# A change to a kernel

A Trainium2 kernel in raw Bass. Each change is traced through the code before it is run; then its result is given, and at the end why.

## The inputs

From the reference program:

~~~python
D_MODEL = 1024
BATCH = 1
SEQ = 512
DEPTH = 1
N_MIXERS = 2
N_ATTN_LAYERS = (DEPTH + N_MIXERS - 1) // N_MIXERS
N_FOURIER_LAYERS = DEPTH // N_MIXERS
N_DIFF_HEADS = 8
DIFF_HEAD_DIM = D_MODEL // N_DIFF_HEADS // 2
DIFF_V_DIM = 2 * DIFF_HEAD_DIM
Q_BLOCK = 128
N_FOURIER_GROUPS = 4
FOURIER_GROUP_DIM = D_MODEL // N_FOURIER_GROUPS
N_EXPERT_GROUPS = 4
EXPERTS_PER_GROUP = 4
N_EXPERTS = N_EXPERT_GROUPS * EXPERTS_PER_GROUP
EXPERT_TOP_K = 2
D_EXPERT = D_MODEL // 2
N_ADA = 6
ADA_INIT_SCALE = 0.5
EPS = 1e-6
DEPTH_2 = 2
N_ATTN_HEADS = 8
HEAD_DIM = D_MODEL // 16
ATTN_DIM = N_ATTN_HEADS * HEAD_DIM
FORGET_BIAS_MEAN = 3.0
POOL_WINDOWS = (2, 4, 8, 16)
N_POOL_GROUPS = len(POOL_WINDOWS)
POOL_GROUP_DIM = D_MODEL // 8
POOL_DIM = N_POOL_GROUPS * POOL_GROUP_DIM
EVEN_IN_DIM = 3 * ATTN_DIM + N_ATTN_HEADS + POOL_DIM
EVEN_MIX_DIM = ATTN_DIM + POOL_DIM
CONV_DIM = D_MODEL
CONV_WIDTH = 31
D_FF = 2816
FFN_CONV_WIDTH = 3
N_EVEN = (DEPTH_2 + 1) // 2
def setup_inputs(seed=0):
    out = dict(first_inputs(seed))
    for name, value in second_inputs(seed + 1).items():
        if name != "x":
            out[name + "_2"] = value
    return out
def setup_inputs(seed=0):
    import zlib
    import numpy as np
    out = dict(_drawn_inputs(seed))
    spreads = {}
    factors = {'norm_mix': 5.969,
     'norm_ffn': 4.306,
     'attn_lam_q1': 200.0,
     'attn_lam_k1': 53.16,
     'attn_lam_q2': 8.0,
     'attn_lam_k2': 8.0,
     'attn_subln': 6.316,
     'router_group_b': 8.0,
     'router_expert_b': 8.0,
     'even_q_norm_g_2': 6.118,
     'even_k_norm_g_2': 4.964,
     'odd_dw_b_2': 3.254,
     'odd_ln_b_2': 6.627,
     'ffn_conv_b_2': 3.172}
    for name, (base, spread) in spreads.items():
        noise = np.random.default_rng([zlib.crc32(name.encode()), seed]).standard_normal(out[name].shape)
        drawn = base * np.exp(spread * noise) if base else spread * noise
        out[name] = __import__('jax').numpy.asarray(drawn.astype(out[name].dtype))
    for name, factor in factors.items():
        out[name] = (out[name] * factor).astype(out[name].dtype)
    return out
~~~

## The kernel

This version passes the check below. Parts that the changes do not touch are left out, as marked.

~~~python
from contextlib import ExitStack
import concourse.bass as bass
from concourse import mybir
F32 = mybir.dt.float32
F32R = mybir.dt.float32r
I32 = mybir.dt.int32
U32 = mybir.dt.uint32
ALU = mybir.AluOpType
ACT = mybir.ActivationFunctionType
AX = mybir.AxisListType
P = 128
T = 512
NT = T // P
D = 1024
KC = D // P
H = 8
DH = 64
NE = 16
NG = 4
# ... lines 20 to 22 left out
FC = FF // P
WIN = (2, 4, 8, 16)
TAPS = 31
# ... lines 26 to 28 left out
PARTS_M = 6
AHEAD_M = 4
FIELDS = 5
# ... lines 32 to 40 left out
BIG = 1e30
# ... lines 42 to 52 left out
LAST_TAPS = TAPS - SHIFTS * LAST_SETS
# ... lines 54 to 82 left out
class Stream:
# ... lines 84 to 86 left out
        self.before = before
# ... lines 88 to 101 left out
    def split_lo(self, dve, i, c):
        s = c % SLOTS
        dve.wait_ge(self.hi_done, i * SLOTS + (c + 1))
        dve.tensor_tensor(self.lo[:, s, :], self.raw[:, s, :], self.hi[:, s, :].bitcast(F32),
                          ALU.subtract).then_inc(self.lo_done, 1)
# ... lines 107 to 113 left out
class ExpertStream:
# ... lines 115 to 125 left out
        loaded, before = self.loaded[c % RING]
# ... lines 127 to 129 left out
    def split_lo(self, dve, base, c):
        dve.wait_ge(self.hi_done, base + (c + 1))
        dve.tensor_tensor(self.lo[c % PARTS_M], self.ring[:, c % RING], self.hi[c % PARTS_M].bitcast(F32),
                          ALU.subtract).then_inc(self.lo_done, 1)
# ... lines 134 to 139 left out
def build(nc, a, out):
    ctx = ExitStack()
    with ctx:
        def sb(name, shape, dt=F32, stack=ctx):
            return stack.enter_context(nc.sbuf_tensor(name, shape, dt))
# ... lines 145 to 154 left out
        w_hi = sb("w_hi", [P, SLOTS, 1024], F32R)
        w_lo = sb("w_lo", [P, SLOTS, 1024], F32R)
# ... lines 157 to 163 stand in the diff
            pos_first = sb("pos_first", [P, P], stack=st)[:, 0:NT]
        sb("tmp_at", [P, 4, T])
# ... lines 166 to 173 left out
        std, rstd = junk[:, 0], junk[:, 1]
        w_r = sb("w_r", [P, KC, NG + NE])
        rounds = sb("rounds", [P, 1], I32)
        rounds_f = sb("rounds_f", [P, 4])
        iota_r = sb("iota_r", [P, P])
# ... lines 179 to 193 left out
        r4 = o_roots[:].rearrange("p a t h -> p (a t h)")[:, 0:12 * NT].rearrange("p (a t) -> p a t", t=NT)
# ... lines 195 to 244 left out
        with ExitStack() as st:
            with ExitStack() as st2:
                sb("h_tok_at", [P, KC * T], stack=st2)
                h_tok = sb("h_tok", [P, NT, D], stack=st2)
# ... lines 249 to 252 left out
            e_hi = sb("e_hi", [P, KC, P], F32R, stack=st)
            e_lo = sb("e_lo", [P, KC, P], F32R, stack=st)
# ... lines 255 to 263 left out
            onehot = sb("onehot", [P, 2, NT, P], F32R, stack=st)
            lg = sb("lg", [P, NT, NG + NE], stack=st)
            r44 = sb("r44", [P, 8, NT, 4], stack=st)
            r16 = sb("r16", [P, 3, NT, NE], stack=st)
            pos = sb("pos", [P, 2, NT], stack=st)
            gates = sb("gates", [P, 2, NT], stack=st)
            gate_parts = sb("gate_parts", [P, 2, 2 * NT], F32R, stack=st)
            numbers = sb("numbers", [P, 2, 2, NT], stack=st)
            slot_table = sb("slot_table", [P, NE, FIELDS], stack=st)
            slot_gate = sb("slot_gate", [P, NE], stack=st)
            slot_rows_f = sb("slot_rows_f", [P, 2, NE], stack=st)
            slot_rows = sb("slot_rows", [P, 2, NE], U32, stack=st)
            slot_late = sb("slot_late", [P, LATE * NT], stack=st)
# ... lines 277 to 283 stand in the diff
            r_tok = e_y0[:, 12 * (NG + NE):12 * (NG + NE) + NT]
# ... lines 285 to 288 left out
        s_dram = nc.dram_tensor("s_dram", (1, D), F32, kind="Internal").ap()
        y_dram = nc.dram_tensor("y_dram", (2 * T + LATE, D), F32, kind="Internal").ap()
        c_dram = nc.dram_tensor("c_dram", (H, T), F32, kind="Internal").ap()
        ps = ctx.enter_context(nc.psum_tensor("ps", [P, 8, T], F32))
        SSQ, RB = 7, 6
        def o_bank(h):
            return SSQ if h < 5 or h == H - 1 else h - 5
        def s_bank(g):
            return 0 if g >= CARRY else g % 2 * 2
# ... lines 298 to 301 left out
        def square_at(j):
            return tmp[:, j] if j < 4 else prod[:, j - 4]
# ... lines 304 to 307 left out
        def turned_at(t):
            return (0, 2, 4, 0)[t]
# ... lines 310 to 316 left out
        def C(name, i=0, w=None):
            s = CONST[name]
            return const[:, s] if w is None else const[:, s.start + i:s.start + i + w]
# ... lines 320 to 329 left out
        in_const, in_x, in_x1, in_param, in_c = sems("in_const in_x in_x1 in_param in_c")
# ... lines 331 to 334 left out
        sm = ExpertStream(sem, a["w_m"], ring, [w_hi[:, s] for s in range(SLOTS)] + [m_hi[:, s] for s in range(PARTS_M - SLOTS)],
# ... lines 336 to 350 left out
        h_turned, h_tok_done, shift_done, h_stored, router_mm = sems("h_turned h_tok_done shift_done h_stored router_mm")
        wr_step, bias_mm, gain_diag_done, shift_in, std_split = sems("wr_step bias_mm gain_diag_done shift_in std_split")
# ... lines 353 to 358 stand in the diff
        y_evicted, scattered, y_free, y_added, y_turned = sems("y_evicted scattered y_free y_added y_turned")
        y_loaded = in_ada
        late_step, late_hi_done, late_lo_done = lam_step, std_split, route_sel
# ... lines 362 to 383 left out
        def shifted_rows(p, g, first, sets):
            n = SHIFTS * (sets - 1) + T
            rows = glu[32 * g:32 * (g + 1), p, first:first + n]
# ... lines 387 to 389 left out
        def _(sp):
# ... lines 391 to 439 left out
            n_rounds = sp.value_load(rounds[0:1, 0:1], min_val=1, max_val=NT)
# ... lines 441 to 498 left out
        def _(act):
# ... lines 500 to 533 left out
            def hi_parts(at, bias=None, after={}):
                for k in range(KC):
                    act.wait_ge(t_done, at + k + 1)
                    if bias is None:
                        ins = act.activation(h_hi[:, k], tmp[:, k % 4], ACT.Copy)
                    else:
                        ins = act.activation(h_hi[:, k], tmp[:, k % 4], ACT.Identity, bias=bias(k))
# ... lines 541 to 579 left out
            def evict_qk(c, bank):
                h, key = (c - KC) // 2, c % 2
# ... lines 582 to 647 left out
            def gain_diagonals():
                act.wait_ge(mod_done, KC + 1)
                for k in range(KC):
# ... lines 651 to 663 stand in the diff
                act.wait_ge(h_turned, t + 1)
                act.activation(h_tok[:, t].rearrange("p (b c) -> p b c", b=2), ps[:, turned_at(t):turned_at(t) + 2], ACT.Copy,
                               scale=r_tok[:, t:t + 1]).then_inc(h_tok_done, 1)
                if t < 2:
                    act.wait_ge(route_sel, t + 1)
                    act.activation((r44[:, 1], r4[:, 9])[t], (r44[:, 0], r4[:, 8])[t], ACT.Exp).then_inc(route_exp, 1)
            act.sem_inc(silu_done, 1)
            act.sem_inc(y_evicted, 1)
            act.wait_ge(rounds_done, 1)
            n_rounds = act.value_load(rounds[0:1, 0:1], min_val=1, max_val=NT)
            def expert_tokens_hi(n):
                act.wait_ge(e_turned, n + 3)
                act.activation(e_hi[:].rearrange("p (b k) c -> p b (k c)", b=2), ps[:, 0:2], ACT.Copy).then_inc(e_hi_done, 1)
            def gate_silu(base, c, n):
                sm.multiplied(act, base, c)
                act.wait_ge(hid_done, n + 1)
                act.activation(e_silu[:], ps[:, 2], ACT.Silu).then_inc(silu_done, 1)
            def hidden_hi(n):
                act.wait_ge(hid_turned, n + 2)
                act.activation(hid_hi[:].rearrange("p f c -> p (f c)"), ps[:, 4], ACT.Copy).then_inc(hid_hi_done, 1)
            def evict_y(base, c, n, s):
                sm.multiplied(act, base, c)
                act.wait_ge(y_free, n + 1)
                act.activation(e_y[s][:].rearrange("p (b c) -> p b c", b=2), ps[:, 5:7], ACT.Copy).then_inc(y_evicted, 1)
# ... lines 688 to 701 left out
            with act.Fori(0, n_rounds) as r:
                base, lap = r * (12 * NE), r * NE
                for c in range(AHEAD_M):
                    sm.split_hi(act, base, lap, c)
                    if c == 1:
                        act.wait_ge(first_turned, r + 2)
                        act.activation(e_hi[:, 0:KC // 2].rearrange("p k c -> p (k c)"), ps[:, 0], ACT.Copy).then_inc(first_hi, 1)
                act.wait_ge(e_turned, r * NE + 3)
                act.activation(e_hi[:, KC // 2:].rearrange("p k c -> p (k c)"), ps[:, 1], ACT.Copy).then_inc(e_hi_done, 1)
                for c in range(8):
                    sm.split_hi(act, base, lap, c + AHEAD_M)
                    if c == 5:
                        gate_silu(base, 3, r * NE)
                expert_tokens_hi(r * NE + 1)
# ... lines 716 to 721 left out
            act.wait_ge(y_evicted, n_rounds * NE + 1)
            for j in range(LATE):
                act.activation(late_hi[:, j], e_y[j][:], ACT.Copy).then_inc(late_hi_done, 1)
# ... lines 725 to 728 left out
            act.activation(std, rms_t[:, 0], ACT.Sqrt, bias=C("eps2"), scale=1.0 / D).then_inc(std_done, 1)
            act.activation(rms_t[:, 1], ps[:, SSQ, 0:P], ACT.Sqrt, bias=C("eps"), scale=1.0 / D).then_inc(std_done, 1)
            act.sem_inc(sq_done, KC)
            act.wait_ge(w2_in, 32)
            act.activation(wf_hi[:], w_f[:], ACT.Copy).then_inc(wf_hi_done, 1)
# ... lines 734 to 833 left out
            def ffn_act(f, n, t_at, i0, c0):
                rms_std(n)
                sb_.split_hi(act, i0, c0 + AHEAD)
                def up(it, first):
                    for c in range(SLOTS):
# ... lines 839 to 843 left out
                        act.activation(tmp[:, c], ps[:, c], ACT.Identity,
                                       scale=PR_at("ffn_w", it, 6, 3 * p + (f * 2 + val) * 3 * FC + 2),
# ... lines 846 to 918 left out
        def _(pe):
# ... lines 920 to 1024 left out
            def values(g):
# ... lines 1026 to 1060 left out
            def turn_scaled(k, t):
                return pe.matmul(ps[:, turned_at(t) + k // 4, k % 4 * P:(k % 4 + 1) * P], x[:, k, t * P:(t + 1) * P],
                                 gain_diag[k], start=(k % 4 == 0), stop=False, skip_group_check=True)
# ... lines 1064 to 1102 left out
            for m in range(2, KC):
# ... lines 1104 to 1106 left out
                for k in range(KC):
# ... lines 1108 to 1112 left out
                    if m == 4 and k == 3:
                        pe.wait_ge(in_param, 48)
                        pe.wait_ge(wr_step, 4)
                        pe.wait_ge(gain_diag_done, KC)
# ... lines 1117 to 1126 left out
            pe.wait_ge(x_new, KC)
            logits(KC - 1)
# ... lines 1129 to 1150 stand in the diff
            pe.wait_ge(route_sel, 3)
            pe.matmul(ps[:, RB, 0:NT * NE], C("before"), r16[:, 0], start=True, stop=False, skip_group_check=True)
            for d in range(1, NT + 1):
# ... lines 1154 to 1160 stand in the diff
            def slots_of(made):
                pe.wait_ge(onehot_done, made)
                for b in range(2 * NT):
                    last = pe.matmul(ps[:, SSQ, 0:NE * FIELDS], onehot[:, b // NT, b % NT],
# ... lines 1165 to 1171 stand in the diff
                for k in range(KC):
                    last = pe.transpose(ps[:, k // 4, k % 4 * P:(k % 4 + 1) * P], e_x[s][:, k * P:(k + 1) * P], C("ident"))
# ... lines 1174 to 1189 stand in the diff
                        pe.wait_ge(e_lo_done, second_half)
                    sm.ready(pe, base, c0 + b)
                    for j in range(2):
                        hi, lo = sm.parts(c0 + b, j, FE)
                        k = 2 * b + j
                        pe.matmul(ps[:, bank], e_hi[:, k], hi, start=(k == 0), stop=False, skip_group_check=True)
                        pe.matmul(ps[:, bank], e_lo[:, k], hi, start=False, stop=False, skip_group_check=True)
                        last = pe.matmul(ps[:, bank], e_hi[:, k], lo, start=False, stop=(k == KC - 1), skip_group_check=True)
                    last.then_inc(sm.used, 1)
# ... lines 1199 to 1204 left out
            def expert_down(base, c0, n):
                pe.wait_ge(hid_lo_done, n + 2)
                pe.wait_ge(y_evicted, n + 1)
# ... lines 1208 to 1227 left out
            pe.sem_inc(sm.used, PARTS_M)
            pe.sem_inc(e_turned, 2)
            pe.sem_inc(hid_turned, 1)
            pe.wait_ge(rounds_done, 1)
            n_rounds = pe.value_load(rounds[0:1, 0:1], min_val=1, max_val=NT)
            with pe.Fori(0, n_rounds) as r:
                n = r * NE
                gather_first(r)
                pe.wait_ge(first_lo, r + 5)
                pe.wait_ge(silu_done, n + 1)
# ... lines 1238 to 1241 left out
                with pe.Fori(0, NE // 2 - 1) as m:
                    pe.wait_ge(e_lo_done, r * NE + m * 2 + 3)
                    expert_pe(r, m * 2 + 1, r * (NE // 2 - 1) + m, 1)
                    pe.wait_ge(e_lo_done, r * NE + m * 2 + 4)
                    expert_pe(r, m * 2 + 2, r * (NE // 2) + m + 1, 0)
                pe.wait_ge(e_lo_done, r * NE + (NE + 1))
                expert_pe(r, NE - 1, 0, 1)
# ... lines 1249 to 1255 stand in the diff
            pe.wait_ge(y_added, NT)
            for k in LAST_FIRST:
                for t in range(NT):
                    pe.matmul(ps[:, k, t * P:(t + 1) * P], y_tok[:, 0, t, k * P:(k + 1) * P], C("ident"), start=(t == 0),
# ... lines 1260 to 1573 left out
        def _(dve):
# ... lines 1575 to 1720 left out
            sa.split_lo(dve, 6, SLOTS - 1)
            dve.wait_ge(in_param, 48)
            dve.wait_ge(late_done, 2 * KC)
            dve.tensor_tensor(wr_part, w_r[:], mod[:, 3 * KC:4 * KC].unsqueeze(2).broadcast_to([P, KC, NG + NE]), ALU.mult)\
# ... lines 1725 to 1732 stand in the diff
                    if m < 7:
                        late_column(6 + LAM_STEPSS // 2 + n + (3 * m if m < 2 else 2 * m + 2))
# ... lines 1735 to 1737 left out
                if m == 2:
# ... lines 1739 to 1742 left out
                    dve.tensor_tensor(w_r[:], w_r[:], scale2[:].unsqueeze(2).broadcast_to([P, KC, NG + NE]), ALU.mult)\
                       .then_inc(wr_step, 1)
                sa.multiplied(dve, 6, m)
                dve.scalar_tensor_tensor(out=x[:, m], in0=ps[:, p_bank(m)], scalar=mod[:, 2 * KC + m:2 * KC + m + 1],
# ... lines 1747 to 1767 stand in the diff
                return tok_table[:, :, :, at:at + 2].rearrange("p b e f -> p f b e")
            def for_both(values):
                return values.unsqueeze(3).broadcast_to([P, 2, 2 * NT, NE])
            chosen_twice = chosen.unsqueeze(1).broadcast_to([P, 2, 2 * NT, NE])
            for n in range(3):
                link(dve.tensor_copy(numbers[:, n // 2, n % 2], C("tok")))
            link(dve.tensor_scalar(numbers[:, 1, 1], C("tok"), float(T), None, ALU.add))
# ... lines 1775 to 1780 stand in the diff
            dve.wait_ge(router_mm, 1)
# ... lines 1782 to 1804 stand in the diff
            link(dve.reciprocal(gates[:, 0], r4[:, 10]))
            link(dve.tensor_tensor(gates[:, 1], gates[:, 0], r4[:, 9], ALU.mult))
            gate = gates[:].rearrange("p n t -> p (n t)")
# ... lines 1808 to 1836 stand in the diff
                                  e_hi[:].bitcast(F32).rearrange("p (b k) c -> p b (k c)", b=2), ALU.subtract)\
                   .then_inc(e_lo_done, 1)
            def hidden_lo(n):
                dve.wait_ge(hid_hi_done, n + 1)
                dve.tensor_tensor(hid_lo[:].rearrange("p f c -> p (f c)"), ps[:, 4],
                                  hid_hi[:].bitcast(F32).rearrange("p f c -> p (f c)"), ALU.subtract).then_inc(hid_lo_done, 1)
            def hidden(base, c, n, e):
                dve.wait_ge(silu_done, n + 2)
# ... lines 1845 to 1862 left out
            dve.sem_inc(hid_done, 1)
            dve.sem_inc(hid_lo_done, 1)
            dve.sem_inc(e_lo_done, 1)
            dve.wait_ge(rounds_done, 1)
# ... lines 1867 to 1872 stand in the diff
                dve.wait_ge(slot_idx, r * 3 + 1)
                dve.scalar_tensor_tensor(out=slot_rows_f[:], in0=over(slot_table[:, :, 2], 1, [P, 2, NE]), scalar=-4096.0,
                                         in1=slot_table[:, :, 0:2].rearrange("p e f -> p f e"), op0=ALU.mult, op1=ALU.add)\
                   .then_inc(slot_idx, 1)
# ... lines 1877 to 1887 stand in the diff
                                  e_hi[:, KC // 2:].bitcast(F32).rearrange("p k c -> p (k c)"), ALU.subtract).then_inc(e_lo_done, 1)
                sm.split_lo(dve, base, 3)
                for c in range(4, 8 + AHEAD_M):
                    sm.split_lo(dve, base, c)
# ... lines 1892 to 1897 left out
                dve.tensor_scalar(iota_r[:], iota_r[:], float(P), None, ALU.add).then_inc(iota_done, 1)
                dve.wait_ge(iota_done, r + 2)
                first_wanted()
                slots_wanted()
            dve.wait_ge(sm.lo_done, n_rounds * (12 * NE) + RING)
            dve.sem_inc(sb_.lo_done, SLOTS)
# ... lines 1904 to 1906 left out
            dve.wait_ge(y_loaded[NT - 1], 16 + 32)
            dve.wait_ge(y_added, NT - 1)
            dve.tensor_tensor(y_tok[:, 0, NT - 1], y_tok[:, 0, NT - 1], y_tok[:, 1, NT - 1], ALU.add).then_inc(y_added, 1)
            dve.wait_ge(late_step, 5 + NT)
            dve.wait_ge(slots_done, n_rounds + 1)
            for j in range(LATE):
                dve.tensor_tensor(onehot[:, j], over(token_at[:, j], 2, [P, NT, P]), over(C("iota"), 1, [P, NT, P]),
                                  ALU.is_equal).then_inc(late_lo_done, 1)
            for j in range(LATE):
                dve.wait_ge(late_hi_done, NT + j + 1)
                dve.tensor_tensor(late_lo[:, j], e_y[j][:], late_hi[:, j].bitcast(F32), ALU.subtract).then_inc(late_lo_done, 1)
            gain = over(PR("norm_final"), 2, [P, KC, 32])
            dve.tensor_tensor(gain_sq, gain, gain, ALU.mult)
            for n, k in enumerate(LAST_FIRST):
# ... lines 1921 to 1923 left out
            sb_.split_lo(dve, 0, 0)
            dve.tensor_tensor(gain_e[:], PR("norm_final"), PR("even_norm"), ALU.mult)
            dve.wait_ge(sq_free, 4 + KC * 4)
            dve.tensor_scalar(rms_t[:, 3], ps[:, SSQ, 0:P], C("eps"), None, ALU.mult).then_inc(rms_step, 1)
            dve.wait_ge(rms_step, 1)
            dve.tensor_tensor(rms_t[:, 0], ps[:, SSQ, P:2 * P], rms_t[:, 3], ALU.add).then_inc(rms_step, 1)
            dve.wait_ge(std_done, 3)
            dve.reciprocal(rstd, std).then_inc(rstd_done, 1)
# ... lines 1932 to 1934 left out
            dve.tensor_tensor(wf_lo[:], w_f[:], wf_hi[:].bitcast(F32), ALU.subtract).then_inc(wf_done, 1)
# ... lines 1936 to 1945 left out
            dve.tensor_copy(sel[0:H, 0], const[0:H, CONST["ident"].start:CONST["ident"].start + 1].broadcast_to([H, P]))\
# ... lines 1947 to 2155 left out
            def last_taps():
# ... lines 2157 to 2159 left out
                for n in range(LAST_TAPS):
                    j = TAPS - LAST_TAPS + n
                    src, w, acc = glu[:, p, j:j + T], PR("dw_w", q * TAPS + j, 1), fresh[n % 2]
                    if n >= 2:
                        dve.wait_ge(dve_tap, before + n - 1)
                        ins = dve.scalar_tensor_tensor(out=conv[:, q] if n == LAST_TAPS - 1 else acc, in0=src, scalar=w, in1=acc,
                                                       op0=ALU.mult, op1=ALU.add)
                    elif n:
                        ins = dve.tensor_scalar(acc, src, w, None, ALU.mult)
                    else:
                        ins = dve.tensor_scalar(acc, src, w, PR("dw_b", q, 1), ALU.mult, ALU.add)
# ... lines 2171 to 2222 left out
            for k in range(KC):
# ... lines 2224 to 2230 left out
                if k == 1:
                    dve.wait_ge(hhi_done, 5 * KC + NG + 1)
                    dve.tensor_tensor(c_lo[:, 0], act_out[:, 0], c_hi[:, 0].bitcast(F32), ALU.subtract).then_inc(hlo_done, 1)
# ... lines 2234 to 2237 left out
        def _(pool):
            def settle(slot):
                return pool.tensor_tensor(pool_carrier[:, slot:slot + 1], C("one"), C("one"), ALU.mult)
            def add_squares(n):
                total = squares_of(n)
                for j in range(1, SUMMED):
# ... lines 2244 to 2246 left out
                    pool.tensor_tensor(total, tmp[:, 0] if j == 1 else total, tmp[:, j % 4], ALU.add).then_inc(sq_free, 2 if j == 1 else 1)
            pool.wait_ge(ada_step, 2 * 6)
            pool.memset(o[:, NT - 1], 0.0).then_inc(zeroed, 1)
# ... lines 2250 to 2256 stand in the diff
            pool.wait_ge(h_tok_done, NT)
            pool.memset(e_y[0][:], 0.0).then_inc(zeroed, 1)
# ... lines 2259 to 2271 left out
            def scatter(r, e, s, copied):
                pool.tensor_copy(dst_e[:, s:s + 1], column(slot_dst, e)).then_inc(idx_ready, 1)
                pool.wait_ge(idx_ready, copied)
                pool.wait_ge(y_evicted, r * NE + e + 2)
# ... lines 2276 to 2434 left out
    for name, key in (("ada_b", "ada_b"), ("norm_mix", "norm_mix"), ("norm_ffn", "norm_ffn"),
                      ("norm_final", "norm_final"), ("subln", "attn_subln"), ("even_norm", "even_norm_g_2"),
                      ("pool_scale", "even_pool_scale_2"), ("odd_norm", "odd_norm_g_2"), ("dw_b", "odd_dw_b_2"),
                      ("ln_g", "odd_ln_g_2"), ("ln_b", "odd_ln_b_2"), ("ffn_norm", "ffn_norm_g_2"),
                      ("ffn_b", "ffn_conv_b_2")):
# ... lines 2440 to 2476 left out
~~~

## The check

Each version is built for the chip and then run in the instruction-level simulator with its race detector on. The run must end, and the outputs must be finite and agree with the reference within bounds. A version can fail by a data race, a semaphore race, a deadlock, NaN or inf, wrong values, a read of memory that it has not written, or a refusal by the build. The simulator fills memory that was never written with NaN and refuses most reads of bytes that still belong to an earlier tile.

## Change 1, to the kernel above

~~~diff
--- before.py
+++ after.py
@@ -157,7 +157,7 @@
         with ExitStack() as st:
             tmp = sb("tmp", [P, 4, T], stack=st)
         with ExitStack() as st:
-            sb("first_of_at", [P, T], stack=st)
+            std_parts = sb("std_parts", [P, NT, P], F32R, stack=st)
             first_of = sb("first_of", [P, NT, P], F32R, stack=st)
             tok_table = sb("tok_table", [P, 2 * NT, NE, FIELDS], F32R, stack=st)
             pos_of = sb("pos_of", [P, 2, NT, NE], stack=st)
@@ -277,7 +277,9 @@
             dst_late = sb("dst_late", [P, LATE], U32, stack=st)
             slot_src, slot_dst = slot_rows[:, 0], slot_rows[:, 1]
             shift_read, shift_rows = e_x[1], e_y[1]
-            std_of = tmp[:, 0].rearrange("p (t c) -> p t c", t=NT)
+            row_kind = slot_table[:, 0:2].rearrange("p e f -> p (e f)")
+            hi_rows, lo_rows, with_hi = row_kind[:, 4:6], row_kind[:, 6:8], row_kind[:, 8:10]
+            std_lo_row, shift_lo_row = lo_rows[:, 1:2], lo_rows[:, 0:1]
             token_at = slot_late[:, 0:LATE * NT].rearrange("p (e t) -> p e t", e=LATE)
             late_hi, late_lo = m_hi, m_lo
             router_c = e_y0[:, 10 * (NG + NE):11 * (NG + NE)]
@@ -353,6 +355,8 @@
         route, route_sel, route_exp, rounds_done = sems("route route_sel route_exp rounds_done")
         onehot_done, slots_done, slot_idx, iota_done, idx_ready = sems("onehot_done slots_done slot_idx iota_done idx_ready")
         first_turned, first_hi, first_lo = lam_mm, bias_mm, wr_step
+        rows_known, std_hi_done, row_parts = route, shift_in, gain_diag_done
+        ROW_STEPS = 5
         e_turned, e_hi_done, e_lo_done = sems("e_turned e_hi_done e_lo_done")
         silu_done, hid_done, hid_turned, hid_hi_done, hid_lo_done = sems(
             "silu_done hid_done hid_turned hid_hi_done hid_lo_done")
@@ -651,13 +655,16 @@
                     act.activation(gain_diag[k], C("ident"), ACT.Copy, scale=scale2[:, k:k + 1]).then_inc(gain_diag_done, 1)
             def shift_by_chunks():
                 act.wait_ge(shift_in, 32)
-                act.activation(shift_rows[:].rearrange("q (k p) -> q k p", k=KC), shift_read[:].rearrange("q (p k) -> q k p", k=KC),
-                               ACT.Copy).then_inc(shift_done, 1)
+                act.wait_ge(rows_known, ROW_STEPS)
+                by_chunks = shift_read[:].rearrange("q (p k) -> q k p", k=KC)
+                act.activation(e_hi[:], by_chunks, ACT.Copy).then_inc(shift_done, 1)
+                act.activation(shift_rows[:].rearrange("q (k p) -> q k p", k=KC), by_chunks, ACT.Copy, scale=shift_lo_row)\
+                   .then_inc(shift_done, 1)
             split_and_square(sa, 6, 0, KC - AHEAD, 1, 0, 2, {3: gain_diagonals, 6: shift_by_chunks})
             rms_std(1)
             act.wait_ge(std_done, 2)
-            for t in range(NT):
-                act.activation(std_of[:, t], std, ACT.Copy, scale=C("pick", t * P, 1)).then_inc(std_split, 1)
+            act.activation(std_parts[:, 0], std, ACT.Copy).then_inc(std_hi_done, 1)
+            act.activation(rstd, std, ACT.Copy, scale=std_lo_row).then_inc(std_hi_done, 1)
             act.activation(scrap[:, 1:2], ones[:, 0:1], ACT.Exp)
             act.wait_ge(rstd_done, 2)
             for t in range(NT):
@@ -1129,22 +1136,23 @@
             rms_sum(1, KC - 1)
             for t in range(2):
                 turn_scaled(KC - 1, t)
-            for k in range(KC // 2):
-                turn_scaled(k, 2)
             pe.wait_ge(std_done, 2)
             pe.matmul(ps[:, SSQ, R_AT:R_AT + NT], std, C("pick").rearrange("p (t c) -> p t c", t=NT)[:, :, 0], start=True,
                       stop=True, skip_group_check=True).then_inc(rb_done, 1)
-            for k in range(KC // 2, KC):
+            for k in range(KC // 2):
                 turn_scaled(k, 2)
-            pe.wait_ge(shift_done, 1)
+            pe.wait_ge(row_parts, KC + 2)
             def add_shift(t):
-                pe.wait_ge(std_split, t + 1)
+                rows = slice(32 * t, 32 * (t + 1))
                 for b in range(2):
-                    last = pe.matmul(ps[:, turned_at(t) + b], std_of[:, t], shift_rows[:, b * T:(b + 1) * T], start=False,
+                    last = pe.matmul(ps[:, turned_at(t) + b], std_parts[rows, 1], e_lo[rows, b * NT:(b + 1) * NT], start=False,
                                      stop=True, skip_group_check=True)
                 last.then_inc(h_turned, 1)
             add_shift(0)
             add_shift(1)
+            for k in range(KC // 2, KC):
+                turn_scaled(k, 2)
+            add_shift(2)
             pe.wait_ge(h_tok_done, 1)
             for k in range(KC // 2):
                 turn_scaled(k, 3)
@@ -1154,7 +1162,6 @@
                 last = pe.matmul(ps[:, RB, d * NE:(NT + 1) * NE], ones[:], r16[:, 0, 0:NT + 1 - d], start=False,
                                  stop=(d == NT), skip_group_check=True)
             last.then_inc(router_mm, 1)
-            add_shift(2)
             for k in range(KC // 2, KC):
                 turn_scaled(k, 3)
             add_shift(3)
@@ -1165,7 +1172,6 @@
                                      tok_table[:, b].rearrange("p e f -> p (e f)"), start=(b == 0), stop=(b == 2 * NT - 1),
                                      skip_group_check=True)
                 last.then_inc(slots_done, 1)
-            slots_of(2)
             def turn_tokens(pair, n, s):
                 pe.wait_ge(fetched[s], pair * 16 + 16)
                 pe.wait_ge(e_lo_done, n + 1)
@@ -1174,16 +1180,19 @@
                 last.then_inc(e_turned, 1)
             def gather_first(r):
                 n = r * NE
-                pe.wait_ge(h_tok_done, NT)
-                pe.wait_ge(onehot_done, r * 3 + 3)
+                pe.wait_ge(onehot_done, r * 3 + 1)
                 pe.wait_ge(e_lo_done, n + 1)
                 for b in range(2):
                     for t in range(NT):
+                        if b == 0:
+                            pe.wait_ge(h_tok_done, t + 1)
                         for j in range(KC // 2):
                             k = b * (KC // 2) + j
                             last = pe.matmul(ps[:, b, j * P:(j + 1) * P], h_tok[:, t, k * P:(k + 1) * P], first_of[:, t].bitcast(F32),
                                              start=(t == 0 and j == 0), stop=(t == NT - 1), skip_group_check=True)
                     last.then_inc(e_turned if b else first_turned, 1)
+                    if b == 0:
+                        slots_of(r * 3 + 3)
             def expert_in(base, c0, bank, second_half=None):
                 for b in range(4):
                     if b == 2 and second_half is not None:
@@ -1249,7 +1258,6 @@
                 turn_hidden(r * NE + (NE - 1))
                 unread(2)
                 expert_down(r * (12 * NE), 12 * NE - 4, r * NE + (NE - 1))
-                slots_of(r * 3 + 6)
             pe.wait_ge(sm.used, n_rounds * (12 * NE) + PARTS_M)
             pe.sem_inc(sb_.used, SLOTS)
             pe.wait_ge(y_evicted, n_rounds * NE + 1)
@@ -1725,8 +1733,28 @@
                .then_inc(wr_step, 1)
             dve.wait_ge(wr_step, 1)
             dve.tensor_reduce(out=wr_sum, in_=wr_part.rearrange("p k n -> p n k"), axis=AX.X, op=ALU.add).then_inc(wr_step, 1)
+            steps = [0]
+            def step(ins):
+                steps[0] += 1
+                ins.then_inc(route, 1)
+                return steps[0]
+            def link(ins):
+                dve.wait_ge(route, step(ins))
+            dve.wait_ge(in_const, 16)
+            link(dve.tensor_reduce(out=row_kind[:, 0:4], in_=C("ident").rearrange("p (t c) -> p c t", t=NT)[:, 0:4], axis=AX.X,
+                                   op=ALU.add))
+            link(dve.tensor_tensor(hi_rows, row_kind[:, 1:3], row_kind[:, 0:1].broadcast_to([P, 2]), ALU.add))
+            link(dve.tensor_tensor(lo_rows, row_kind[:, 1:3], row_kind[:, 3:4].broadcast_to([P, 2]), ALU.add))
+            link(dve.tensor_tensor(with_hi[:, 0:1], hi_rows[:, 0:1], std_lo_row, ALU.subtract))
+            link(dve.tensor_tensor(with_hi[:, 1:2], hi_rows[:, 1:2], shift_lo_row, ALU.subtract))
             for m in range(KC):
                 c = m + AHEAD
+                if m == KC - 1:
+                    dve.wait_ge(shift_done, 2)
+                    dve.wait_ge(gain_diag_done, KC)
+                    dve.scalar_tensor_tensor(out=e_lo[:].rearrange("p k c -> p (k c)"),
+                                             in0=e_hi[:].bitcast(F32).rearrange("p k c -> p (k c)"), scalar=with_hi[:, 1:2],
+                                             in1=shift_rows[:], op0=ALU.mult, op1=ALU.add).then_inc(row_parts, 1)
                 if SLOTS <= c < 2 * SLOTS:
                     sa.split_lo(dve, 6, c)
                 for n in range(3 if m < 2 else 2):
@@ -1747,21 +1775,10 @@
                                          in1=x[:, m], op0=ALU.mult, op1=ALU.add).then_inc(x_new, 1)
             dve.sem_inc(sm.lo_done, RING)
             dve.sem_inc(t_done, KC)
-            steps = [0]
-            def link(ins):
-                steps[0] += 1
-                ins.then_inc(route, 1)
-                dve.wait_ge(route, steps[0])
             def over(ap, axis, shape):
                 return ap.unsqueeze(axis).broadcast_to(shape)
             T4, G4 = [P, NT, 4], [P, NT, NG, 4]
             pri = over(C("pri"), 1, T4)
-            def first_max(values, top, key, key_max, onehot_out):
-                link(dve.tensor_reduce(out=top, in_=values, axis=AX.X, op=ALU.max))
-                link(dve.tensor_tensor(key, values, over(top, 2, T4), ALU.is_equal))
-                link(dve.tensor_tensor(key, key, pri, ALU.mult))
-                link(dve.tensor_reduce(out=key_max, in_=key, axis=AX.X, op=ALU.max))
-                link(dve.tensor_tensor(onehot_out, key, over(key_max, 2, T4), ALU.is_equal))
             TN, TE = [P, NT, NG + NE], [P, NT, NE]
             chosen = r16[:, 1:3].rearrange("p n t e -> p (n t) e")
             def fields(at):
@@ -1775,6 +1792,9 @@
             for j in range(LATE):
                 link(dve.tensor_scalar(dst_late[:, j:j + 1], C("tok")[:, 0:1], FAR, float(2 * T + j), ALU.mult, ALU.add))
             dve.tensor_scalar(iota_r[:], C("iota"), 1.0, None, ALU.add).then_inc(iota_done, 1)
+            dve.wait_ge(std_hi_done, 32 + 2)
+            dve.scalar_tensor_tensor(out=std_parts[:, 1], in0=std_parts[:, 0].bitcast(F32), scalar=with_hi[:, 0:1], in1=rstd,
+                                     op0=ALU.mult, op1=ALU.add).then_inc(row_parts, 1)
             dve.wait_ge(rb_done, 2)
             dve.reciprocal(r_tok, ps[:, SSQ, R_AT:R_AT + NT]).then_inc(rstd_done, 1)
             dve.wait_ge(rstd_done, 2)
@@ -1782,23 +1802,81 @@
             link(dve.tensor_tensor(lg[:], ps[:, RB, 0:NT * (NG + NE)].rearrange("p (t n) -> p t n", t=NT), over(r_tok, 2, TN),
                                    ALU.mult))
             link(dve.tensor_tensor(lg[:], lg[:], over(router_c, 1, TN), ALU.add))
-            group, choice1, choice2 = r44[:, 3], r44[:, 6], r44[:, 7]
-            first_max(lg[:, :, 0:NG], r4[:, 0], r44[:, 2], r4[:, 1], group)
-            dve.tensor_tensor(r44[:, 0], lg[:, :, 0:NG], over(r4[:, 0], 2, T4), ALU.subtract).then_inc(route_sel, 1)
-            link(dve.tensor_tensor(r16[:, 0].rearrange("p t (g e) -> p t g e", g=NG),
-                                   lg[:, :, NG:].rearrange("p t (g e) -> p t g e", g=NG), over(group, 3, G4), ALU.mult))
-            link(dve.tensor_reduce(out=r44[:, 4], in_=r16[:, 0].rearrange("p t (g e) -> p t e g", g=NG), axis=AX.X,
-                                   op=ALU.add))
-            first_max(r44[:, 4], r4[:, 4], r44[:, 2], r4[:, 5], choice1)
-            link(dve.scalar_tensor_tensor(out=r44[:, 5], in0=choice1, scalar=-BIG, in1=r44[:, 4], op0=ALU.mult, op1=ALU.add))
-            first_max(r44[:, 5], r4[:, 6], r44[:, 2], r4[:, 7], choice2)
-            dve.tensor_tensor(r4[:, 8], r4[:, 6], r4[:, 4], ALU.subtract).then_inc(route_sel, 1)
-            for n, choice in ((1, choice1), (2, choice2)):
-                link(dve.tensor_tensor(r16[:, n].rearrange("p t (g e) -> p t g e", g=NG), over(group, 3, G4),
-                                       over(choice, 2, G4), ALU.mult))
+            def by_group(values):
+                return values.rearrange("p t (g e) -> p t g e", g=NG)
+            def by_four(values):
+                return values.rearrange("p t (g e) -> p (t g) e", g=NG)
+            def each(values):
+                return over(values.rearrange("p t g -> p (t g)"), 2, [P, NT * NG, 4])
+            group, group_top, group_key, group_max = r44[:, 3], r4[:, 0], r44[:, 2], r4[:, 1]
+            tops, tops2, key_max = r44[:, 4], r44[:, 6], r44[:, 5]
+            key, choice1, choice2 = r16[:, 0], r16[:, 1], r16[:, 2]
+            rest = pos_of[:, 0]
+            pri_all = over(C("pri"), 1, [P, NT * NG, 4])
+            all_lg, group_lg = by_group(lg[:, :, NG:]), lg[:, :, 0:NG]
+            dve.tensor_reduce(out=tops, in_=all_lg, axis=AX.X, op=ALU.max).then_inc(route, 1)
+            step_a = steps[0] + 1
+            steps[0] = step_a
+            step_g = step(dve.tensor_reduce(out=group_top, in_=group_lg, axis=AX.X, op=ALU.max))
+            dve.wait_ge(route, step_a)
+            step_a = step(dve.tensor_tensor(by_group(key), all_lg, over(tops, 3, G4), ALU.is_equal))
+            dve.wait_ge(route, step_g)
+            step_g = step(dve.tensor_tensor(group_key, group_lg, over(group_top, 2, T4), ALU.is_equal))
+            dve.wait_ge(route, step_a)
+            step_a = step(dve.tensor_tensor(by_four(key), by_four(key), pri_all, ALU.mult))
+            dve.wait_ge(route, step_g)
+            step_g = step(dve.tensor_tensor(group_key, group_key, pri, ALU.mult))
+            dve.wait_ge(route, step_a)
+            step_a = step(dve.tensor_reduce(out=key_max, in_=by_group(key), axis=AX.X, op=ALU.max))
+            dve.wait_ge(route, step_g)
+            step_g = step(dve.tensor_reduce(out=group_max, in_=group_key, axis=AX.X, op=ALU.max))
+            dve.wait_ge(route, step_a)
+            step_a = step(dve.tensor_tensor(by_four(choice1), by_four(key), each(key_max), ALU.is_equal))
+            dve.wait_ge(route, step_g)
+            step_g = step(dve.tensor_tensor(group, group_key, over(group_max, 2, T4), ALU.is_equal))
+            dve.wait_ge(route, step_a)
+            step_a = step(dve.scalar_tensor_tensor(out=by_group(rest), in0=by_group(choice1), scalar=-BIG, in1=all_lg, op0=ALU.mult,
+                                                   op1=ALU.add))
+            dve.tensor_tensor(r44[:, 0], group_lg, over(group_top, 2, T4), ALU.subtract).then_inc(route_sel, 1)
+            dve.wait_ge(route, step_a)
+            step_a = step(dve.tensor_reduce(out=tops2, in_=by_group(rest), axis=AX.X, op=ALU.max))
+            step_g = step(dve.tensor_tensor(by_group(choice1), by_group(choice1), over(group, 3, G4), ALU.mult))
+            dve.wait_ge(route, step_a)
+            step_a = step(dve.tensor_tensor(by_four(key), by_four(rest), each(tops2), ALU.is_equal))
+            step_g = step(dve.tensor_tensor(r44[:, 7], tops2, tops, ALU.subtract))
+            dve.wait_ge(route, step_a)
+            step_a = step(dve.tensor_tensor(by_four(key), by_four(key), pri_all, ALU.mult))
+            dve.wait_ge(route, step_g)
+            step_g = step(dve.tensor_tensor(r44[:, 7], r44[:, 7], group, ALU.mult))
+            dve.wait_ge(route, step_a)
+            step_a = step(dve.tensor_reduce(out=key_max, in_=by_group(key), axis=AX.X, op=ALU.max))
+            dve.wait_ge(route, step_g)
+            dve.tensor_reduce(out=r4[:, 8], in_=r44[:, 7], axis=AX.X, op=ALU.add).then_inc(route_sel, 1)
+            dve.wait_ge(route, step_a)
+            link(dve.tensor_tensor(by_four(choice2), by_four(key), each(key_max), ALU.is_equal))
+            link(dve.tensor_tensor(by_group(choice2), by_group(choice2), over(group, 3, G4), ALU.mult))
             dve.tensor_tensor(r16[:, 0], r16[:, 1], r16[:, 2], ALU.add).then_inc(route_sel, 1)
-            link(dve.tensor_tensor(fields(0), chosen_twice, for_both(numbers[:].rearrange("p f n t -> p f (n t)")), ALU.mult))
-            link(dve.tensor_copy(tok_table[:, :, :, 2], chosen))
+            step(dve.tensor_tensor(fields(0), chosen_twice, for_both(numbers[:].rearrange("p f n t -> p f (n t)")), ALU.mult))
+            step(dve.tensor_copy(tok_table[:, :, :, 2], chosen))
+            dve.wait_ge(router_mm, 2)
+            step_a = step(dve.tensor_reduce(out=rounds_f[:, 0:1], in_=ps[:, RB, NT * NE:(NT + 1) * NE], axis=AX.X, op=ALU.max))
+            step_g = step(dve.scalar_tensor_tensor(out=pos_first, in0=ps[:, RB, 0:NT * NE].rearrange("p (t e) -> p t e", t=NT)[:, :, 0],
+                                                   scalar=1.0, in1=r16[:, 0, :, 0], op0=ALU.add, op1=ALU.mult))
+            dve.wait_ge(route, step_a)
+            link(dve.tensor_scalar(rounds_f[:, 1:2], rounds_f[:, 0:1], float(P), 1.0, ALU.is_gt, ALU.add))
+            for n in (2, 3):
+                link(dve.scalar_tensor_tensor(out=rounds_f[:, n:n + 1], in0=rounds_f[:, 0:1], scalar=float(n * P),
+                                              in1=rounds_f[:, n - 1:n], op0=ALU.is_gt, op1=ALU.add))
+            dve.tensor_copy(rounds[:], rounds_f[:, 3:4]).then_inc(rounds_done, 1)
+            def slots_wanted():
+                for n in range(2):
+                    dve.tensor_tensor(onehot[:, n], over(pos[:, n], 2, [P, NT, P]), over(iota_r[:], 1, [P, NT, P]),
+                                      ALU.is_equal).then_inc(onehot_done, 1)
+            def first_wanted():
+                dve.tensor_tensor(first_of[:], over(pos_first, 2, [P, NT, P]), over(iota_r[:], 1, [P, NT, P]),
+                                  ALU.is_equal).then_inc(onehot_done, 1)
+            dve.wait_ge(iota_done, 1)
+            first_wanted()
             dve.wait_ge(route_exp, 2)
             link(dve.tensor_reduce(out=r4[:, 2], in_=r44[:, 1], axis=AX.X, op=ALU.add))
             link(dve.scalar_tensor_tensor(out=r4[:, 10], in0=r4[:, 9], scalar=1.0, in1=r4[:, 2], op0=ALU.add, op1=ALU.mult))
@@ -1808,29 +1886,12 @@
             link(dve.tensor_copy(gate_parts[:, 0], gate))
             link(dve.tensor_tensor(gate_parts[:, 1], gate, gate_parts[:, 0].bitcast(F32), ALU.subtract))
             link(dve.tensor_tensor(fields(3), chosen_twice, for_both(gate_parts[:].bitcast(F32)), ALU.mult))
-            dve.wait_ge(router_mm, 2)
             link(dve.scalar_tensor_tensor(out=pos_of[:].rearrange("p n t e -> p n (t e)"),
                                           in0=ps[:, RB, 0:NT * NE].unsqueeze(1).broadcast_to([P, 2, NT * NE]), scalar=1.0,
                                           in1=r16[:, 1:3].rearrange("p n t e -> p n (t e)"), op0=ALU.add, op1=ALU.mult))
             link(dve.tensor_reduce(out=pos[:].rearrange("p n t -> p (n t)"), in_=pos_of[:].rearrange("p n t e -> p (n t) e"),
                                    axis=AX.X, op=ALU.add))
-            link(dve.tensor_tensor(pos_first, pos_of[:, 0, :, 0], pos_of[:, 1, :, 0], ALU.add))
-            def slots_wanted():
-                for n in range(2):
-                    dve.tensor_tensor(onehot[:, n], over(pos[:, n], 2, [P, NT, P]), over(iota_r[:], 1, [P, NT, P]),
-                                      ALU.is_equal).then_inc(onehot_done, 1)
-            def first_wanted():
-                dve.tensor_tensor(first_of[:], over(pos_first, 2, [P, NT, P]), over(iota_r[:], 1, [P, NT, P]),
-                                  ALU.is_equal).then_inc(onehot_done, 1)
-            dve.wait_ge(iota_done, 1)
             slots_wanted()
-            link(dve.tensor_reduce(out=rounds_f[:, 0:1], in_=ps[:, RB, NT * NE:(NT + 1) * NE], axis=AX.X, op=ALU.max))
-            link(dve.tensor_scalar(rounds_f[:, 1:2], rounds_f[:, 0:1], float(P), 1.0, ALU.is_gt, ALU.add))
-            for n in (2, 3):
-                link(dve.scalar_tensor_tensor(out=rounds_f[:, n:n + 1], in0=rounds_f[:, 0:1], scalar=float(n * P),
-                                              in1=rounds_f[:, n - 1:n], op0=ALU.is_gt, op1=ALU.add))
-            dve.tensor_copy(rounds[:], rounds_f[:, 3:4]).then_inc(rounds_done, 1)
-            first_wanted()
             def expert_tokens_lo(n):
                 dve.wait_ge(e_hi_done, n + 1)
                 dve.tensor_tensor(e_lo[:].rearrange("p (b k) c -> p b (k c)", b=2), ps[:, 0:2],
@@ -1867,6 +1928,10 @@
             n_rounds = dve.value_load(rounds[0:1, 0:1], min_val=1, max_val=NT)
             with dve.Fori(0, n_rounds) as r:
                 base = r * (12 * NE)
+                sm.split_lo(dve, base, 0)
+                dve.wait_ge(first_hi, r + 2)
+                dve.tensor_tensor(e_lo[:, 0:KC // 2].rearrange("p k c -> p (k c)"), ps[:, 0],
+                                  e_hi[:, 0:KC // 2].bitcast(F32).rearrange("p k c -> p (k c)"), ALU.subtract).then_inc(first_lo, 1)
                 dve.wait_ge(slots_done, r + 1)
                 dve.wait_ge(idx_ready, r * COPIES + 1)
                 dve.tensor_copy(slot_table[:].rearrange("p e f -> p (e f)"), ps[:, SSQ, 0:NE * FIELDS]).then_inc(slot_idx, 1)
@@ -1877,11 +1942,7 @@
                 dve.wait_ge(slot_idx, r * 3 + 2)
                 dve.tensor_scalar(slot_rows[:], slot_rows_f[:], 4096.0, None, ALU.add).then_inc(slot_idx, 1)
                 dve.tensor_tensor(slot_gate[:], slot_table[:, :, 3], slot_table[:, :, 4], ALU.add)
-                sm.split_lo(dve, base, 0)
                 sm.split_lo(dve, base, 1)
-                dve.wait_ge(first_hi, r + 2)
-                dve.tensor_tensor(e_lo[:, 0:KC // 2].rearrange("p k c -> p (k c)"), ps[:, 0],
-                                  e_hi[:, 0:KC // 2].bitcast(F32).rearrange("p k c -> p (k c)"), ALU.subtract).then_inc(first_lo, 1)
                 sm.split_lo(dve, base, 2)
                 dve.wait_ge(e_hi_done, r * NE + 1)
                 dve.tensor_tensor(e_lo[:, KC // 2:].rearrange("p k c -> p (k c)"), ps[:, 1],
@@ -2250,7 +2311,7 @@
             pool.sem_inc(idx_ready, 1)
             pool.wait_ge(x_new, 1)
             pool.memset(e_x[0][:], 0.0).then_inc(zeroed, 1)
-            pool.wait_ge(shift_done, 1)
+            pool.wait_ge(shift_done, 2)
             pool.memset(e_x[1][:], 0.0).then_inc(zeroed, 1)
             pool.wait_ge(rounds_done, 1)
             n_rounds = pool.value_load(rounds[0:1, 0:1], min_val=1, max_val=NT)
~~~

### Trace

1. The hunks in order.
- Allocation: `first_of_at` becomes `std_parts` [P, NT, P] F32R, 2 KiB either way.
- Views: `std_of` goes. `row_kind` and its slices now sit in `slot_table`.
- Aliases: `rows_known`=`route`, `std_hi_done`=`shift_in`, `row_parts`=`gain_diag_done`.
- ACT: `shift_by_chunks` writes `e_hi` and `shift_rows` (two `shift_done`). Four `std_split` increments go; two `std_hi_done` increments come.
- PE: `add_shift` uses 32-row slices, and its place moves.
- PE: `slots_of(2)` and `slots_of(r*3+6)` go; `slots_of(r*3+3)` stands in `gather_first`, and its waits change.
- DVE: `step`/`link` move up, five row links are added, `e_lo` is written at m=7, and `std_parts[:, 1]` is written.
- DVE: routing is rewritten in two chains, `first_wanted` precedes `slots_wanted`, and the first half of `e_lo` moves ahead of the `slot_table` copy.
- Pool: waits `shift_done` 2.

2. Row masks. `C("ident")` viewed as c, t and summed over t gives `row_kind[p, c]` = 1 where p%32 == c, for c = 0..3. `hi_rows` = {0,1} and {0,2}; `lo_rows` = {1,3} and {2,3}. `std_lo_row` is {2,3}, `shift_lo_row` is {1,3}. `with_hi[0]` is +1 on {0,1} and -1 on {2,3}; `with_hi[1]` is +1 on {0,2} and -1 on {1,3}. Row 0 is hi·hi, row 1 hi·lo, row 2 lo·hi, row 3 lo·lo, other rows zero. The sum is std times shift, if std repeats over each 32-row group. The 32-wide gain form `over(PR("norm_final"), 2, [P, KC, 32])` points to that layout, though the lines for this norm are left out. The index range 0..9 fits in `slot_table[:, 0:2]` (10 values). There are five links and `ROW_STEPS` is 5.

3. Shapes of `add_shift`: stationary [32, 128], moving `e_lo[rows, b*4:(b+1)*4]` [32, 4, 128] = 512 columns, one bank. Do different row tiles meet in one bank? t=0 writes banks 0,1; t=1 writes 2,3; t=2 writes 4,5; t=3 writes 0,1 again only after `h_tok_done` 1. The row tiles 0, 32, 64 therefore go to separate banks, which meets the rule of the Trainium skill's PSUM page on row tiles. Closed.

4. Could m=7 on DVE hang? It waits `shift_done` 2 from ACT hook 6. Hook 3 must run with no more than `x_new` 4, since PE at m=4 waits `gain_diag_done` KC. By the same helper hook 6 needs at most `x_new` 7, which m=0..6 give. ACT's wait for `route` 5 is met before the m loop. Closed.

5. Counts of `row_parts`. DVE waits `gain_diag_done` 8, increments to 9, and after `dve.wait_ge(std_hi_done, 32 + 2)` to 10. PE waits KC+2 = 10. ACT's `std_hi_done` increments follow its own wait for 32. Consistent.

6. Buffers `e_hi`/`e_lo` in early use. ACT next writes `e_hi` after `first_turned` r+2, which PE raises after passing `row_parts` 10, so DVE's read of `e_hi` is over. DVE next writes `e_lo` after `first_hi`, which follows PE's in-order matmuls behind `add_shift(3)`. `slot_table` is rewritten only after `slots_done` 1. Whether these addresses hold attention data at that time lies in left-out allocation lines.

7. Routing chains. The first reduce is n, `step_g` is n+1; waiting n before the `is_equal` is enough because DVE is a strict FIFO. `choice1` is multiplied by `group` after a wait on the later `rest` step, which covers `group`'s lower number. `key` is rewritten after the `choice1` comparison was waited for. `route_sel` gets 3 as before: the difference, `r4[:, 8]`, and `r16[:, 0]`. `fields(0)` and column 2 have no own wait, but the later `wait_ge(route, step_a)` covers both before the one-hot. No fault.

8. `onehot_done`: `first_wanted` gives 1, `slots_wanted` gives 2 and 3. In round r `gather_first` waits r*3+1, then `slots_of(r*3+3)`. At r=0: 1 and 3. At r=1: 4 and 6, since each round adds three with first before slots. Consistent inside the loop.

9. `slots_done`: who raises it, and how often? Before, `slots_of(2)` once plus one `slots_of(r*3+6)` per round gave n_rounds+1. Now the only printed call is inside `gather_first(r)`, once per round, giving n_rounds. In the loop DVE waits `slots_done, r + 1`: r=0 needs 1, the last round needs n_rounds, both met. After the loop stands the unchanged line `dve.wait_ge(slots_done, n_rounds + 1)`. With n_rounds=1 the semaphore stands at 1 and the wait asks 2. Could a left-out line supply it? The in-loop wait r+1 allowed no spare increment before it, and no printed call of `gather_first` stands after the loop. The wait is not met.

10. `std_split`: the removed ACT loop gave NT = 4 increments. The name is reused: `late_step, late_hi_done, late_lo_done = lam_step, std_split, route_sel`. ACT raises `late_hi_done` LATE times after the rounds. DVE still waits `dve.wait_ge(late_hi_done, NT + j + 1)`, which asks 5 at j=0. LATE is left out, but `onehot[:, j]` for j in range(LATE) indexes an axis of size 2, so LATE is at most 2. The semaphore now ends at 2 or less. A hidden further four would have made the old wait pass early, before ACT's `late_hi` write, so it cannot be assumed. This is a second, independent stop on the same queue.

11. What hangs on DVE there: `late_lo` is never written, and the later `sb_.split_lo(dve, 0, 0)`, the rms steps and the whole second layer stand behind it. ACT then waits for DVE results such as those of the next norms. The run cannot end.

12. PSUM neighbours of the moved `slots_of`. It writes SSQ (7) after `onehot_done` 3, and DVE's `r_tok` read of SSQ is earlier in that queue. DVE's position reads of RB (6) are in another bank. In later rounds the previous copy out of SSQ precedes the one-hots waited for. No collision.

13. Weighing. The split routing chains close by printed lines, and so do the row masks and early buffers but for the left-out lines named in steps 2 and 6. Two waits keep totals whose increments were removed: `slots_done` n_rounds+1 against n_rounds, and `late_hi_done` NT+1 against at most 2. Both hold on every schedule. The `slots_done` wait is met first. The forecast is a hang after the expert rounds; the small alternative is a race in unseen overlays of `e_hi`/`e_lo` reported earlier.

Verdict before the run: it deadlocks (chance of passing: 3 in 100).

### Result

The version failed with a data race.

~~~text
PsumBankConflict: PSUM bank conflict (core 0): PE WRITE(ps) and the earlier Activation READ(ps) both use PSUM bank 0, partitions 0-31, and nothing orders them: the earlier instruction is Activation instruction #253 and engine PE is only synchronized with Activation instructions through #251.
Prior Instruction I-1202 : ACT Activation wait:S[h_turned]>=4 out=[dt.float32@h_tok_set+3072:[[4096, 128], [1, 1024]]] in=[dt.float32@ps_set:[[4096, 128], [1, 1024]], 0, dt.float32@e_y0_set+243:[[1024, 128], [1, 1]], 0] func=ActivationFunctionType.Copy  update:S[h_tok_done]++1
Current Instruction I-4550 :  PE Matmult wait:S[h_tok_done]>=1 out=[dt.float32@ps_set:[[4096, 128], [1, 128]]] in=[dt.float32@first_of_set:[[512, 128], [1, 128]], dt.float32@h_tok_set:[[4096, 128], [1, 128]]] start_tensor_calc=True stop_tensor_calc=False tile_size=(128, 128) tile_position=(0, 0) 
~~~

## Trying a fix

The message sets PE's first gather matmul, whose printed wait is `h_tok_done` 1, against Activation #253, the `h_tok[:, 3]` copy, which waits `h_turned` 4. PE is synchronized through #251. `turned_at(3)` is 0, so that copy reads banks 0 and 1; `gather_first` starts in bank 0. The change replaced `h_tok_done` NT by `t + 1`, which protects the `h_tok` operand but not the bank. A repair must order all four copies before the first write. Moving t=3 elsewhere would need free banks that left-out lines may use. Steps 9 and 10 name two lost totals: one `slots_done` increment and NT of `std_split`. Restoring them at their producers, with PE waiting for the last one-hots, serves the printed waits and likely any left-out ones.

~~~diff
--- before.py
+++ after.py
@@ -666,4 +666,5 @@
             act.activation(std_parts[:, 0], std, ACT.Copy).then_inc(std_hi_done, 1)
             act.activation(rstd, std, ACT.Copy, scale=std_lo_row).then_inc(std_hi_done, 1)
+            act.sem_inc(std_split, NT)
             act.activation(scrap[:, 1:2], ones[:, 0:1], ACT.Exp)
             act.wait_ge(rstd_done, 2)
@@ -1181,10 +1182,9 @@
             def gather_first(r):
                 n = r * NE
+                pe.wait_ge(h_tok_done, NT)
                 pe.wait_ge(onehot_done, r * 3 + 1)
                 pe.wait_ge(e_lo_done, n + 1)
                 for b in range(2):
                     for t in range(NT):
-                        if b == 0:
-                            pe.wait_ge(h_tok_done, t + 1)
                         for j in range(KC // 2):
                             k = b * (KC // 2) + j
@@ -1259,4 +1259,6 @@
                 unread(2)
                 expert_down(r * (12 * NE), 12 * NE - 4, r * NE + (NE - 1))
+            pe.wait_ge(onehot_done, n_rounds * 3 + 3)
+            pe.sem_inc(slots_done, 1)
             pe.wait_ge(sm.used, n_rounds * (12 * NE) + PARTS_M)
             pe.sem_inc(sb_.used, SLOTS)
~~~

With `h_tok_done` at NT, every copy out of banks 0 and 1 precedes the gather. The final one-hot count is 3 + 3 * n_rounds, so PE's new wait is met, and `slots_done` then reaches n_rounds + 1. `std_split` regains its NT before the late copies. The remaining risks are left-out users of the reused `shift_in` and `gain_diag_done`, and overlays of `std_parts`, `e_hi` and `e_lo`. The printed orderings hold, so passing is somewhat more likely than not. Chance of passing: 66 in 100.

The patched version passed the check.

The run confirms the three hunks together; it proves none alone, and the version was not run on a chip. The race is cured. Given up is overlap of the gather's first matmuls with the copies of t=2 and t=3; with the copy of t=3 that overlap was the fault itself. "A repair must order all four copies" says too much: banks 0 and 1 are read only by the copies of t=0 and t=3, while those of t=1 and t=2 need only precede the matmuls that read their `h_tok` rows. The wait still has to be for NT, because the copy of t=3 gives the fourth increment of `h_tok_done`. What left-out lines wait for or occupy was a guess.

## Why change 1 failed

The case is decided by the rule that two engines on one PSUM bank and quadrant must be ordered, whatever tensor the reader feeds. It comes from the run's own refusal and from the Trainium skill's PSUM page. By that page an overlap on trn2 raises `PSUM_COLLISION` and gives wrong reads; whether the timing would make them meet is not run. Before the change, the full count at the head of `gather_first` protected both the `h_tok` operand and the banks.

The trace in hindsight. Step 12 was too narrow. What it says of the moved `slots_of` and banks 7 and 6 holds, but it ended "No collision" without asking about banks 0 and 1, which `gather_first` writes around that call. Step 8 read the new `gather_first` but counted only `onehot_done`. No step asked what the removed `pe.wait_ge(h_tok_done, NT)` had protected. Step 3 already held the key fact, that t=3 uses banks 0 and 1.

The counts of steps 9 and 10 hold on the printed lines, but neither hang was seen, because the race came first. The patched version restores both totals at their producers, and its pass shows that the waits are then met. Step 13 looked for a race only in SBUF overlays.

To carry over. When a full-count wait before PSUM writes is split into per-item waits, check it against every outstanding reader of the destination bank as well as against the operand being read.
